# A change to a kernel

A Trainium2 kernel in raw Bass. Each change is traced through the code before it is run; then its result is given, and at the end why.

## The inputs

From the reference program:

~~~python
D_MODEL = 2048
BATCH = 1
SEQ = 512
DEPTH = 1
CHUNK = 64
N_BRANCH = 4
BRANCH_W = D_MODEL // 4
GMLP_BLOCK = 128
GMLP_GROUPS = 4
GMLP_GW = BRANCH_W // GMLP_GROUPS
HEAD_DIM = 64
N_Q_HEADS = BRANCH_W // HEAD_DIM
N_KV_HEADS = 2
Q_PER_KV = N_Q_HEADS // N_KV_HEADS
WINDOW = 128
WIN_CHUNKS = WINDOW // CHUNK
POOL_WINDOWS = (2, 4, 8, 16)
POOL_GROUPS = 4
POOL_GW = BRANCH_W // POOL_GROUPS
POOL_OUT_GW = D_MODEL // POOL_GROUPS
CONV_W = 31
D_FF = -(-8 * D_MODEL // (3 * 256)) * 256
IN_A = 2 * BRANCH_W
IN_B_Q = N_Q_HEADS * HEAD_DIM
IN_B_KV = N_KV_HEADS * HEAD_DIM
IN_B = IN_B_Q + 2 * IN_B_KV
IN_C = BRANCH_W
IN_D = 2 * BRANCH_W
D_IN = IN_A + IN_B + IN_C + IN_D
NEG = float(np.finfo(np.float32).min)
kernel_name = "hybrid_gated_parallel_mixers_chunk_causal"
_drawn_inputs = setup_inputs
def setup_inputs(seed: int = 0) -> dict:
    key = jax.random.key(seed)
    ks = jax.random.split(key, 32)
    L, D = DEPTH, D_MODEL
    def nrm(k, shape, scale):
        return jax.random.normal(k, shape, jnp.float32) * scale
    def gain(k, shape):
        return 1.0 + nrm(k, shape, 0.05)
    return {
        "x": nrm(ks[0], (BATCH, SEQ, D), 1.0),
        "norm_mix_pre": gain(ks[1], (L, D)),
        "norm_mix_post": gain(ks[2], (L, D)),
        "norm_ffn_pre": gain(ks[3], (L, D)),
        "norm_ffn_post": gain(ks[4], (L, D)),
        "w_in": nrm(ks[5], (L, D, D_IN), D ** -0.5),
        "a_vnorm_g": gain(ks[6], (L, BRANCH_W)),
        "a_vnorm_b": nrm(ks[7], (L, BRANCH_W), 0.02),
        "a_w_s": nrm(ks[8], (L, GMLP_GROUPS, GMLP_BLOCK, GMLP_BLOCK), GMLP_BLOCK ** -0.5),
        "a_b_s": gain(ks[9], (L, GMLP_GROUPS, GMLP_BLOCK)),
        "a_w_out": nrm(ks[10], (L, BRANCH_W, D), BRANCH_W ** -0.5),
        "b_sinks": nrm(ks[11], (L, N_Q_HEADS), 0.5),
        "b_w_out": nrm(ks[12], (L, BRANCH_W, D), BRANCH_W ** -0.5),
        "c_w_map": nrm(ks[13], (L, POOL_GROUPS, POOL_GW, POOL_OUT_GW), POOL_GW ** -0.5),
        "c_scale": gain(ks[14], (L, D)),
        "d_w_dw": nrm(ks[15], (L, CONV_W, BRANCH_W), CONV_W ** -0.5),
        "d_b_dw": nrm(ks[16], (L, BRANCH_W), 0.02),
        "d_ln_g": gain(ks[17], (L, BRANCH_W)),
        "d_ln_b": nrm(ks[18], (L, BRANCH_W), 0.02),
        "d_w_out": nrm(ks[19], (L, BRANCH_W, D), BRANCH_W ** -0.5),
        "w_gate": nrm(ks[20], (L, N_BRANCH, D, D), D ** -0.5),
        "b_gate": nrm(ks[21], (L, N_BRANCH, D), 0.02),
        "w_o": nrm(ks[22], (L, D, D), D ** -0.5),
        "w_ffn_in": nrm(ks[23], (L, D, 2 * D_FF), D ** -0.5),
        "w_ffn_out": nrm(ks[24], (L, D_FF, D), D_FF ** -0.5),
    }
def setup_inputs(seed=0):
    import zlib
    import numpy as np
    out = dict(_drawn_inputs(seed))
    spreads = {}
    factors = {'a_vnorm_g': 3.343,
     'a_vnorm_b': 8.0,
     'a_b_s': 3.03,
     'b_sinks': 8.0,
     'd_b_dw': 3.766,
     'd_ln_g': 2.732,
     'd_ln_b': 8.0,
     'b_gate': 8.0}
    for name, (base, spread) in spreads.items():
        noise = np.random.default_rng([zlib.crc32(name.encode()), seed]).standard_normal(out[name].shape)
        drawn = base * np.exp(spread * noise) if base else spread * noise
        out[name] = __import__('jax').numpy.asarray(drawn.astype(out[name].dtype))
    for name, factor in factors.items():
        out[name] = (out[name] * factor).astype(out[name].dtype)
    return out
~~~

## The kernel

This version passes the check below. Parts that the changes do not touch are left out, as marked.

~~~python
from contextlib import ExitStack
import numpy as np
import concourse.bass as bass
from concourse import mybir
F32 = mybir.dt.float32
F16 = mybir.dt.float16
I32 = mybir.dt.int32
ALU = mybir.AluOpType
ACT = mybir.ActivationFunctionType
AX = mybir.AxisListType
P = 128
D = 2048
S = 512
HS = S // 2
KT = D // P
KP = KT // 2
BW = 512
BT = BW // P
# ... lines 19 to 34 left out
FFN_BANK = (0, 2, 4, 0)
WSCALE = 256.0
UNSCALE = 1.0 / WSCALE
UW = KP * P
STAGES, RING = 8, 4
SU = 7
N_IN = 13
PAIRS = KT // 2
C_D, C_B, C_AV, C_AU, C_C = 0, 4, 7, 9, 11
BRANCHES = (3, 1, 0, 2)
PLAIN_O, PLAIN_FFN = 2, 4
# ... lines 46 to 53 left out
E_UNIT = [O_UNIT[c] - 1 for c in range(PAIRS - 4, PAIRS)]
# ... lines 55 to 57 left out
U_END = U_X + SU * NX
# ... lines 59 to 62 left out
E_G, E_O = N_IN, N_IN + 4
E_F = E_O + PAIRS
UNIT_AT, UNIT_W, UNIT_SUMS, FREED = [], [], [], []
# ... lines 66 to 71 left out
def strassen_units(cs, width=UW, order=range(7)):
# ... lines 73 to 110 left out
DONE = [None] * U_END
FIRST_FFN = [(E_UNIT + [U_F + i for i in range(4)])[n] for n in (0, 4, 1, 5, 2, 3, 6, 7)]
for n, u in enumerate([u for u in range(U_F) if u not in E_UNIT] + FIRST_FFN + list(range(U_F + 4, U_END))):
    DONE[u] = n + 1
RING_UNITS = [u for u in range(U_END) if u not in E_UNIT]
WSLOT, WPREV = {u: n % RING for n, u in enumerate(RING_UNITS)}, dict(zip(RING_UNITS[RING:], RING_UNITS))
V_PRE, V_POST, V_FPRE, V_FPOST, V_CS = 0, KT, 2 * KT, 3 * KT, 4 * KT
V_BG = 5 * KT
V_DW = V_BG + 4 * KT
V_DB = V_DW + CONV_W * BT
V_LG = V_DB + BT
V_LB = V_LG + BT
NV = V_LB + BT
# ... lines 124 to 129 stand in the diff
    def up(self):
        self.n += 1
        return self.n
    def now(self):
        return self.n
def at(base, per_turn=0, turn=None):
    return base if turn is None else turn * per_turn + base
def block_program(nc, x, w_in, w_gate, w_branch, w_c, w_o, w_ffn_in, w_ffn_out, vecs_d, rows_d, ws_d,
                  out, x2_spill, t_spill, y_spill):
    with ExitStack() as ctx:
        def sb(name, shape, dt):
            return ctx.enter_context(nc.sbuf_tensor(name, shape, dt))
        def sem(name):
            return ctx.enter_context(nc.semaphore(name))
        K2 = KT * S
        b2 = BT * S
        stage = sb("stage", [P, STAGES, UW], F32)
        wq = sb("wq", [P, RING, 2, UW], F16)
        region_t = sb("region_t", [P, K2], F32)
        region_f = sb("region_f", [P, K2 + K2 + K2 // 2 + K2], F32)
        work = sb("work", [P, 2304], F32)
        vecs = sb("vecs", [P, NV], F32)
# ... lines 152 to 157 left out
        rinv_sb = sb("rinv_sb", [P, S], F32)
        std = sb("std", [P, S], F32)
# ... lines 160 to 166 left out
        def view(region, start, n, dt, pattern=None, **sizes):
            v = region[:, start:start + n]
            if dt != F32:
                v = v.bitcast(dt)
            return v.rearrange(pattern, **sizes) if pattern else v
        H, O, E, X = 0, K2, 2 * K2, 2 * K2 + K2 // 2
# ... lines 173 to 179 left out
        a_v = view(region_f, O, b2, F32, "p (k s) -> p k s", k=BT)
        key = view(region_f, O + 2 * b2, S, F16, "p (l s) -> p l s", l=2)
        val = view(region_f, O + 2 * b2 + S, S, F32)
# ... lines 183 to 188 left out
        E_UP = E + NR + BT * P + 2 * P
        sig1_0 = view(region_f, E_UP, S, F32)
# ... lines 191 to 193 left out
        x_in = view(region_f, X, K2, F32, "p (k s) -> p k s", k=KT)
        conv = view(region_f, X, b2, F32, "p (k s) -> p k s", k=BT)
        c_x = conv
        prob_t = view(region_f, X + b2, b2, F16, "p (u l m q) -> p u l m q", u=2, l=2, m=2)
        sig0_0 = view(region_f, X + b2 + HS, S, F32)
        t_h = view(region_f, O + 2 * b2, 4 * S, F32, "p (u q s) -> p u q s", u=2, q=4)
        a_vn = view(region_f, X + 2 * b2, b2, F32, "p (m c) -> p m c", m=NB)
        a_u = view(region_f, X + 3 * b2, b2, F32, "p (k s) -> p k s", k=BT)
        merged = view(region_f, X, K2, F16, SET, **set_sizes)
        h2 = merged
        f = view(region_f, 0, FP * 3 * HS, F16, "p (i q l s) -> p i q l s", i=FP, q=3, l=2)
        FREE = FP * 3 * HS
        f_pair = [view(region_f, FREE + j * 5 * HS, 5 * HS, F32, "p (q s) -> p q s", q=5) for j in range(2)]
# ... lines 207 to 213 stand in the diff
        tset = view(region_t, 0, K2, F16, "p (q i l s) -> p q i l s", q=4, i=KP, l=2)
        ffn = view(region_f, 0, K2, F32, "p (k s) -> p k s", k=KT)
        x2b = view(region_t, 0, K2, F32, "p (h k s) -> p h k s", h=2, k=KT)
        squares = view(work, 0, 4 * S, F32, "p (u s) -> p u s", u=4)
        copies = view(work, 0, 3 * HS, F32, "p (u s) -> p u s", u=3)
        cb = view(work, 3 * HS, 2 * S, F32, "p (t s) -> p t s", t=2)
        o_square = view(work, 3 * HS + 2 * S, S, F32)
# ... lines 221 to 232 left out
        psum = ctx.enter_context(nc.psum_tensor("psum", [P, 8, S], F32))
        rinv = psum[:, 6, :]
# ... lines 235 to 237 left out
        vecs_landed, rows_landed, ws_landed = sem("vecs_landed"), sem("rows_landed"), sem("ws_landed")
# ... lines 239 to 243 left out
        t_back = [[sem(f"t_back{p}_{q}") for q in range(4)] for p in range(3)]
        consts_ready, ident_zero, ident_ready, posi_ready = (
            sem("consts_ready"), sem("ident_zero"), sem("ident_ready"), sem("posi_ready"))
        cs_ready, wst_masked = sem("cs_ready"), sem("wst_masked")
        hi_ready, lo_ready, sums_made, unit_done = sem("hi_ready"), sem("lo_ready"), sem("sums_made"), sem("unit_done")
        copied, c_read, sig_ready, sig_used = sem("copied"), sem("c_read"), sem("sig_ready"), sem("sig_used")
        t_made, t_hi, t_lo, v_made = sem("t_made"), sem("t_hi"), sem("t_lo"), sem("v_made")
        evicted0, evicted1 = sem("evicted0"), sem("evicted1")
# ... lines 252 to 258 stand in the diff
            sem(n) for n in ("conv_done", "mean_done", "centered", "csq_ready", "var_done",
                             "cstd_ready", "cnorm_ready", "silu_ready", "d_hi", "d_lo"))
        vt_done, vt_ready, s_done, s_used, s_shift, exp_ready, prob_ready, pt_done, pt_ready = (
            sem(n) for n in ("vt_done", "vt_ready", "s_done", "s_used", "s_shift", "exp_ready",
                             "prob_ready", "pt_done", "pt_ready"))
        pv_done, b_hi, b_lo = sem("pv_done"), sem("b_hi"), sem("b_lo")
        qk_lo, vt_lo, pt_lo = sem("qk_lo"), sem("vt_lo"), sem("pt_lo")
# ... lines 266 to 270 left out
        y_used, merged_ready, m_hi, m_lo = (
            sem(n) for n in ("y_used", "merged_ready", "m_hi", "m_lo"))
# ... lines 273 to 286 left out
        def tile_set(s, k):
            return s[:, :, k % 2, k // 2, :, :]
        block = ctx.enter_context(nc.Block())
        @block.sync
        def _(sp):
            def load(q, src, width=UW):
                if PREV[q] is not None:
                    sp.wait_ge(lo_ready, FREED[PREV[q]])
                sp.dma_start(stage[:, SLOT[q], 0:width], src).then_inc(landed[SLOT[q]], 16)
# ... lines 296 to 302 stand in the diff
            for q in range(8, 4 * N_IN):
                load(q, w_in[q])
            q = 4 * N_IN
            for jj in range(PAIRS):
                for j, b in enumerate(BRANCHES):
                    for i in range(4):
                        load(q + i, w_gate[jj, j, i])
# ... lines 310 to 427 left out
        def _(pool):
# ... lines 429 to 443 left out
            pool.wait_ge(ident_ready, 1)
            pool.wait_ge(posi_ready, 1)
# ... lines 446 to 452 stand in the diff
            for g in range(BT):
                if g >= 2:
                    pool.wait_ge(win_used, g - 1)
                src = c_x[:, g, :]
                for k in range(g + 1):
                    d = 1 << k
                    dst = squares[:, 2 * (g % 2) + (g - k) % 2, :]
                    nc.gpsimd.tensor_copy(dst[:, 0:d], src[:, 0:d]).then_inc(pool_step, 1)
                    step.up()
                    last = nc.gpsimd.tensor_tensor(dst[:, d:S], src[:, d:S], src[:, 0:S - d], ALU.add)
                    last.then_inc(pool_step, 1)
                    pool.wait_ge(pool_step, step.up())
                    src = dst
# ... lines 466 to 494 left out
            for i, first, n, half in POOL_ADDS:
                pool.wait_ge(y_scaled, i + 1)
                some = x2_part(first, n, half)
                nc.gpsimd.tensor_tensor(some, some, part(ffn, first, n, half), ALU.add).then_inc(y_pool, 1)
        @block.scalar
        def _(act):
            def hi(u):
                q = UNIT_AT[u]
                if UNIT_SUMS[u]:
                    act.wait_ge(sums_made, UNIT_SUMS[u])
                else:
                    act.wait_ge(landed[SLOT[q]], LANDS[q])
                if u in E_UNIT:
                    dst = wq_e[:, E_UNIT.index(u), 0, 0:UNIT_W[u]]
                elif 4 <= u < 8:
                    dst = wq_t[:, u - 4, 0, 0:UNIT_W[u]]
                else:
                    dst = wq[:, WSLOT[u], 0, 0:UNIT_W[u]]
                    if u >= RING:
                        act.wait_ge(unit_done, DONE[WPREV[u]])
                nc.scalar.activation(dst, stage[:, SLOT[q], 0:UNIT_W[u]], ACT.Copy, scale=WSCALE).then_inc(hi_ready, 1)
            def hi_chunk(n):
                for q in range(4 * n, 4 * n + 4):
                    act.wait_ge(landed[q % STAGES], 16 * (q // STAGES + 1))
# ... lines 519 to 530 stand in the diff
            def norm_root(i, src, done, value, eps=RMS_EPS):
                act.wait_ge(done, value)
                nc.scalar.activation(rms[:, i, :], src, ACT.Sqrt, scale=1.0 / D, bias=eps).then_inc(rms_ready, 1)
            def load_sqrt_table():
# ... lines 535 to 553 stand in the diff
                nc.scalar.activation(prob[:, u % 2, :, lo_key:], prob[:, u % 2, :, lo_key:], ACT.Exp).then_inc(exp_ready, 1)
                nc.scalar.activation(smax[:, 1, :], smax[:, 1, :], ACT.Exp).then_inc(exp_ready, 1)
            def evict_prob_t(u):
# ... lines 557 to 560 left out
                nc.scalar.activation(prob_t[:, u % 2, 0, m0:, :], psum[:, 4 + m0:6, :], ACT.Copy).then_inc(pt_ready, 1)
# ... lines 562 to 567 left out
            def tasks(k):
# ... lines 569 to 583 left out
                if k in (18, 19):
                    act.wait_ge(cnorm_ready, 1)
                    for i in range(2 * (k - 18), 2 * (k - 18) + 2):
                        nc.scalar.activation(conv[:, i, :], conv[:, i, :], ACT.Silu,
                                             scale=vecs[:, V_LG + i:V_LG + i + 1],
                                             bias=vecs[:, V_LB + i:V_LB + i + 1]).then_inc(silu_ready, 1)
                if k == 19:
                    act.wait_ge(silu_ready, BT)
                    nc.scalar.activation(d_out[:, :, 0, :], conv[:, :, :], ACT.Copy).then_inc(d_hi, 1)
                if k == 25:
                    act.wait_ge(lnvar_ready, NB)
                    nc.scalar.activation(lnrs[:, :], lnmv[:, :, 1], ACT.Sqrt, bias=LN_EPS).then_inc(lnstd_ready, 1)
                if k == 29:
                    act.wait_ge(au_ready, BT)
                    nc.scalar.activation(a_out[:, :, 0, :], a_u[:, :, :], ACT.Copy).then_inc(a_hi, 1)
                if k == 32:
# ... lines 600 to 634 stand in the diff
                act.wait_ge(t_made, i + 1)
                nc.scalar.activation(tset[:, :, i, 0, :], t_h[:, i % 2], ACT.Copy).then_inc(t_hi, 1)
            def first_gate(j):
# ... lines 638 to 656 stand in the diff
                hi(u + 8)
            for j in range(4):
                first_gate(j)
            def merged_high(jj):
                act.wait_ge(merged_ready, jj + 1)
                for t in range(2):
                    nc.scalar.activation(merged[:, :, t, jj, 0, :], acc[:, t, :].rearrange("p (h s) -> p h s", h=2),
                                         ACT.Copy).then_inc(m_hi, 1)
            def keep_product(u, cs, i):
                act.wait_ge(unit_done, DONE[u])
# ... lines 667 to 669 left out
            def gate(jj, j):
                b, u, cs = BRANCHES[j], U_G + GU * (jj - 1) + (SU + 1) * j, CS_G + 4 * (jj - 1) + j
                col = V_BG + b * KT + 2 * jj
# ... lines 673 to 679 left out
                hi(u + 7)
# ... lines 681 to 691 stand in the diff
                    gate(jj, j)
            def t_high_merged(i):
                act.wait_ge(t_made, KP + i + 1)
                nc.scalar.activation(tset[:, :, i, 0, :], t_m[i % 3], ACT.Copy).then_inc(t_hi, 1)
            act.wait_ge(unit_done, DONE[U_O - 4])
# ... lines 697 to 699 left out
            def norm_tile(u, dst, gain, j, sums):
# ... lines 701 to 705 left out
                nc.scalar.activation(dst[:, j, :], psum[:, t, :], ACT.Copy,
                                     scale=vecs[:, gain + j:gain + j + 1]).then_inc(evicted1 if t else evicted0, 1)
# ... lines 708 to 919 left out
        def _(dve):
            step, adds = Count(), Count()
            V = nc.vector
            def lo(u):
                q, w = UNIT_AT[u], UNIT_W[u]
                if u in E_UNIT:
                    slot = wq_e[:, E_UNIT.index(u)]
                elif 4 <= u < 8:
                    slot = wq_t[:, u - 4]
                else:
                    slot = wq[:, WSLOT[u]]
                dve.wait_ge(hi_ready, u + 1)
                V.scalar_tensor_tensor(out=slot[:, 1, 0:w], in0=stage[:, SLOT[q], 0:w], scalar=WSCALE,
                                       in1=slot[:, 0, 0:w], op0=ALU.mult, op1=ALU.subtract).then_inc(lo_ready, 1)
            def lo_chunk(n):
                slots = wq_t if n % 2 else wq
                dve.wait_ge(hi_ready, 4 * n + 4)
                V.scalar_tensor_tensor(out=slots[:, :, 1, :], in0=stage[:, 4 * (n % 2):4 * (n % 2) + 4, :], scalar=WSCALE,
                                       in1=slots[:, :, 0, :], op0=ALU.mult, op1=ALU.subtract).then_inc(lo_ready, 4)
# ... lines 939 to 992 left out
            dve.wait_ge(dve_step, step.now())
            V.reciprocal(poolfix[:, :, :], poolfix[:, :, :]).then_inc(dve_step, 1)
            dve.wait_ge(dve_step, step.up())
            for g, w in enumerate(POOL_WINDOWS):
                ins = V.tensor_scalar(poolfix[:, g, :], poolfix[:, g, :], float(w), None, ALU.mult)
# ... lines 998 to 1034 stand in the diff
                keys = 2 * P - k0
                pu = prob[:, u % 2, :, k0:]
# ... lines 1037 to 1040 left out
                bank = psum[:, 2:4, :].rearrange("p b (k j) -> p (b k) j", k=2)[:, :, k0:]
# ... lines 1042 to 1059 left out
                V.tensor_tensor(smax[:, 2, :], smax[:, 2, :], smax[:, 1, :], ALU.add).then_inc(dve_step, 1)
# ... lines 1061 to 1063 left out
                V.reciprocal(smax[:, 3, :], smax[:, 2, :]).then_inc(dve_step, 1)
                dve.wait_ge(dve_step, step.up())
# ... lines 1066 to 1076 stand in the diff
                                ALU.subtract).then_inc(vt_lo, 1)
            def probs_low(u):
                m0 = 0 if u >= 2 else 1
                dve.wait_ge(pt_ready, u + 1)
                V.tensor_tensor(prob_t[:, u % 2, 1, m0:, :], psum[:, 4 + m0:6, :], prob_t[:, u % 2, 0, m0:, :],
                                ALU.subtract).then_inc(pt_lo, 1)
# ... lines 1083 to 1113 left out
            def tasks(k):
# ... lines 1115 to 1166 left out
                if k == 30:
                    dve.wait_ge(a_hi, 1)
                    V.tensor_tensor(a_out[:, :, 1, :], a_u[:, :, :], a_out[:, :, 0, :], ALU.subtract).then_inc(a_lo, 1)
                if k in (27, 31):
                    for g, w in list(enumerate(POOL_WINDOWS))[0 if k == 27 else 2:2 if k == 27 else 4]:
                        dve.wait_ge(win_ready, g + 1)
                        V.scalar_tensor_tensor(out=c_x[:, g, :], in0=squares[:, 2 * (g % 2), :], scalar=1.0 / w,
                                               in1=c_x[:, g, :], op0=ALU.mult, op1=ALU.subtract).then_inc(win_used, 1)
# ... lines 1175 to 1194 stand in the diff
                i = 2 * (4 * jj + j)
                dve.wait_ge(unit_done, DONE[y_unit])
                if j == 0 and jj >= 1:
                    dve.wait_ge(m_lo, 2 * jj)
                for t in range(2):
                    c = V_CS + 2 * jj + t
                    scale = vecs[:, c:c + 1] if BRANCHES[j] == 2 else UNSCALE
# ... lines 1202 to 1234 left out
            for j in range(4):
                B, k = U_G0 + 5 * j, 2 * (N_IN + j)
                tasks(k)
                lo(B + 4)
# ... lines 1239 to 1241 left out
                    make_s3(U_G, 0)
                lo(B + 5)
# ... lines 1244 to 1249 stand in the diff
                    h_sums(3 * j + 2)
                if j < 3:
                    h_t_low(3 * j + 1)
                else:
                    make_s2(U_G, 0)
                    make_s1(U_G, 0)
# ... lines 1256 to 1264 stand in the diff
                dve.wait_ge(m_lo, 2 * i + 2)
                if i >= 3:
                    dve.wait_ge(t_lo, KP + i - 2)
                V.tensor_tensor(t.rearrange("p (h r) s -> p h r s", h=2), merged[:, :, :, i, 0, :], merged[:, :, :, i, 1, :],
                                ALU.add).then_inc(dve_step, 1)
                dve.wait_ge(dve_step, step.up())
# ... lines 1271 to 1276 stand in the diff
                lo(u + 4)
                lo(u + 5)
# ... lines 1279 to 1282 left out
                if following:
                    make_s3(*following)
# ... lines 1285 to 1295 stand in the diff
                if j == 1 and 3 <= jj < 6:
                    m_sums(jj - 3)
                lo(u + 11)
                dve.wait_ge(sig_ready, 2 * cs + 2)
                merge(jj, j, u + SU, (cb[:, 0, :], cb[:, 1, :]))
# ... lines 1301 to 1435 left out
            def x_low(i):
                t_low(i, t_ffn[:, i % 2], 2 * KP + i + 1)
# ... lines 1438 to 1631 left out
        def _(pe):
            mm = nc.tensor.matmul
            def three(bank, w, w_at, x_hi, x_lo, start, stop):
                to = psum[:, bank, :]
                if len(x_hi.shape) == 3:
                    to = to.rearrange("p (h s) -> p h s", h=2)
                mm(to, w[:, 0, w_at:w_at + P], x_hi, start=start, stop=False)
                mm(to, w[:, 0, w_at:w_at + P], x_lo, start=False, stop=False)
                return mm(to, w[:, 1, w_at:w_at + P], x_hi, start=False, stop=stop)
# ... lines 1641 to 1662 left out
            def keep_clock(n):
                for _ in range(n):
                    mm(psum[:, 4, 0:P], ones[:, :], ident[:, :], start=True, stop=True)
# ... lines 1666 to 1679 left out
            def gather_others(half):
                some = slice(2 * half, 2 * half + 2)
# ... lines 1682 to 1692 left out
            def spread_half(half):
                pe.wait_ge(irms_ready, 5 - half)
                for m in (2 * half, 2 * half + 1):
                    last = mm(psum[:, RINV_BANK[half], m * P:m * P + P], irms[:, 3, m:m + 1].to_broadcast([P, P]), ident[:, :],
# ... lines 1697 to 1706 stand in the diff
                                  skip_group_check=True)
                last.then_inc(sum_ready, 1)
            def spread(i, bank=6):
                pe.wait_ge(irms_ready, i + 1)
                for m in range(NB):
                    last = mm(psum[:, bank, m * P:m * P + P], irms[:, i, m:m + 1].to_broadcast([P, P]), ident[:, :],
                              start=True, stop=True)
                last.then_inc(rinv_ready, 1)
            def first_chunk():
                for k in range(KT):
                    if k % 4 == 0:
                        pe.wait_ge(lo_ready, k // 4 + 1)
                    pe.wait_ge(h_lo, k + 1)
                    xk = tile_set(h, k)
                    for t in range(2):
# ... lines 1722 to 1727 stand in the diff
                for k, c in ([(k, c) for k in range(FFN_TURNS) for c in range(2)] +
                             [(k, c) for c in range(2) for k in range(FFN_TURNS, KT)]):
                    if c == 0:
                        pe.wait_ge(h_lo, KT + k + 1)
                    if k % 4 == 0:
                        pe.wait_ge(lo_ready, (U_F + k // 4 if c else E_UNIT[k // 4]) + 1)
                    xk = tile_set(h2, k)
# ... lines 1735 to 1746 left out
            def scores(u):
# ... lines 1748 to 1752 left out
                for p in range(4):
                    to = psum[:, 2 + p // 2, (p % 2) * 2 * P + k0:(p % 2) * 2 * P + 2 * P]
# ... lines 1755 to 1786 left out
            def tasks(k):
# ... lines 1788 to 1807 left out
                    heads(k - 18)
# ... lines 1809 to 1815 stand in the diff
                    for i in range(BT):
                        last = nc.tensor.transpose(psum[:, 7, i * P:i * P + P], a_v[:, i, m * P:m * P + P], ident[:, :])
# ... lines 1818 to 1826 left out
            def branch(u, j, g):
                b = BRANCHES[j]
                src, kts = ((a_out, BT), (b_out, BT), (c_out, 1), (d_out, BT))[b]
# ... lines 1830 to 1838 left out
            def strassen(s, u, cs, first=False, units=0, chunks=0, turn=None):
# ... lines 1840 to 1854 left out
                pe.wait_ge(lo_ready, at(u + 5, units, turn))
                pe.wait_ge(copied, at(3 * cs + 2, 3 * chunks, turn))
                product(u + 4, Q1, lambda i: tset[:, 0, i], False)
                pe.wait_ge(lo_ready, at(u + 6, units, turn))
                product(u + 5, Q4, lambda i: s[:, 1, 1, i], True)
                pe.wait_ge(lo_ready, at(u + 7, units, turn))
                pe.wait_ge(c_read, at(3 * cs + 1, 3 * chunks, turn))
# ... lines 1862 to 1884 stand in the diff
                u, n = U_G0 + 5 * j, N_IN + j
                pe.wait_ge(evicted0, E_G + j)
                plain_tile(u, 0, h, wq)
                tasks(2 * n + 1)
                pe.wait_ge(evicted1, E_G + j)
# ... lines 1890 to 2049 left out
    w_in = np.concatenate([_by_k(proj[:, order[:2 * P]]), _halves(proj[:, order[2 * P:]])]).reshape(-1, P, UW)
# ... lines 2051 to 2069 left out
    vecs = np.concatenate([by_tile(a[n][0]) for n in (
        "norm_mix_pre", "norm_mix_post", "norm_ffn_pre", "norm_ffn_post", "c_scale", "b_gate",
        "d_w_dw", "d_b_dw", "d_ln_g", "d_ln_b")], axis=1)
# ... lines 2073 to 2089 left out
~~~

## The check

Each version is built for the chip and then run in the instruction-level simulator with its race detector on. The run must end, and the outputs must be finite and agree with the reference within bounds. A version can fail by a data race, a semaphore race, a deadlock, NaN or inf, wrong values, a read of memory that it has not written, or a refusal by the build. The simulator fills memory that was never written with NaN and refuses most reads of bytes that still belong to an earlier tile. The race detector takes semaphore waits and drains, with what follows from them, as order. Queue order serves between TensorE's matmuls and transposes, except in the row-tile case below; on another engine it does not order a compute instruction's write after an earlier compute instruction's read, whatever the distance. It also counts as data races, when nothing orders them, two engines on one PSUM bank and 32-partition quadrant, reads included; two matmuls from different row tiles of one tiling mode into one bank and quadrant; and two Pool instructions in which different Q7 cores both read or both write the same 16 partitions, the cores being counted from each operand's start partition. A wait on an engine's compute instruction covers its earlier compute instructions. Most reads of SBUF or PSUM bytes last written under another tensor's name are refused, padding included.

## Change 1, to the kernel above

~~~diff
--- before.py
+++ after.py
@@ -124,6 +124,7 @@
 R_VG, R_VB, R_BS, R_SK = 0, BW, 2 * BW, 3 * BW
 NR = 3 * BW + 8
 HALF0, HALF1 = slice(0, 64), slice(64, 128)
+SQ_SLOT = (0, 1, 2, 3, 1, 2, 3, 1)
 class Count:
     def __init__(self):
         self.n = 0
@@ -207,7 +208,7 @@
         f_sums = view(region_f, FREE + 10 * HS, 4 * HS, F16, "p (q l s) -> p q l s", q=4, l=2)
         f_sums_words = view(region_f, FREE + 10 * HS, 4 * HS, F32, "p (q s) -> p q s", q=4)
         spare = stage[:, 1:4, :].rearrange("p u n -> p (u n)")
-        x_squares = view(region_t, 0, K2, F32, "p (k s) -> p k s", k=KT)
+        x_squares = view(region_t, 0, 2 * b2, F32, "p (u k s) -> p u k s", u=4, k=2)
         query = view(region_t, 0, b2, F16, "p (k l s) -> p k l s", k=BT, l=2)
         prob = view(region_t, b2, b2, F32, "p (u k j) -> p u k j", u=2, k=4)
         wq_t = view(region_t, 2 * b2, 2 * b2, F16, "p (u l n) -> p u l n", u=4, l=2)
@@ -252,7 +253,8 @@
         x_squared, sq_ready, sq_used = sem("x_squared"), sem("sq_ready"), sem("sq_used")
         sum_ready, rms_ready, rinv_ready = sem("sum_ready"), sem("rms_ready"), sem("rinv_ready")
         irms_ready, rinv_copied = sem("irms_ready"), sem("rinv_copied")
-        xr_ready, h_hi, h_lo = sem("xr_ready"), sem("h_hi"), sem("h_lo")
+        h_hi, h_lo, rinv_scaled = sem("h_hi"), sem("h_lo"), sem("rinv_scaled")
+        gate_open, qk_hi, gelu_ready, gate_scaled = sem("gate_open"), sem("qk_hi"), sem("gelu_ready"), sem("gate_scaled")
         mix_scaled = sem("mix_scaled")
         glu_ready = sem("glu_ready")
         conv_done, mean_done, centered, csq_ready, var_done, cstd_ready, cnorm_ready, silu_ready, d_hi, d_lo = (
@@ -296,7 +298,9 @@
             sp.dma_start(vecs[:, :], vecs_d).then_inc(vecs_landed, 16)
             for i in range(PAIRS):
                 sp.dma_start(x_in[:, 2 * i:2 * i + 2, :], x[:, 2 * i:2 * i + 2, :]).then_inc(x_landed[i], 16)
-            for q in range(8):
+                if i % 2 == 0:
+                    load(i // 2, w_in[i // 2])
+            for q in range(4, 8):
                 load(q, w_in[q])
             sp.dma_start(rows, rows_d.partition_broadcast(P)).then_inc(rows_landed, 16)
             sp.dma_start(wst, ws_d).then_inc(ws_landed, 16)
@@ -446,7 +450,7 @@
             nc.gpsimd.memset(wst[HALF1, :, 0:CHUNK], 0.0).then_inc(wst_masked, 1)
             pool.wait_ge(wst_masked, 1)
             for i in range(BT):
-                pool.wait_ge(evicted1, i + 1)
+                pool.wait_ge(gate_open, i + 1)
                 nc.gpsimd.tensor_tensor(glu[:, i, :], squares[:, 2 * (i % 2), :], squares[:, 2 * (i % 2) + 1, :],
                                         ALU.mult).then_inc(glu_ready, 1)
             pool.wait_ge(evicted1, C_C + 2)
@@ -519,12 +523,6 @@
                 act.wait_ge(unit_done, DONE[4 * (n - 2) + 3])
                 dst = (wq_t if n % 2 else wq)[:, :, 0, :]
                 nc.scalar.activation(dst, stage[:, 4 * (n % 2):4 * (n % 2) + 4, :], ACT.Copy, scale=WSCALE).then_inc(hi_ready, 4)
-            def evict0(u, dst, func=ACT.Identity, **kw):
-                act.wait_ge(unit_done, DONE[u])
-                nc.scalar.activation(dst, psum[:, 0, :], func, scale=UNSCALE, **kw).then_inc(evicted0, 1)
-            def evict1(u, dst, func=ACT.Identity, **kw):
-                act.wait_ge(unit_done, DONE[u])
-                nc.scalar.activation(dst, psum[:, 1, :], func, scale=UNSCALE, **kw).then_inc(evicted1, 1)
             def mean_root(src, n, eps, done, value, ready):
                 act.wait_ge(done, value)
                 nc.scalar.activation(std[:, :], src, ACT.Sqrt, scale=1.0 / n, bias=eps).then_inc(ready, 1)
@@ -535,19 +533,39 @@
                 nc.scalar.activation(warm[:, :], ones[:, 0:1], ACT.Sqrt).then_inc(act_step, 1)
             act.wait_ge(consts_ready, 1)
             load_sqrt_table()
-            for b in range(PAIRS):
+            act.wait_ge(vecs_landed, 16)
+            def x_high(b):
                 act.wait_ge(x_landed[b], 16)
-                for k, n in ((2 * b, 2),) if b < PAIRS - 1 else ((KT - 2, 1), (KT - 1, 1)):
-                    nc.scalar.activation(x_squares[:, k:k + n, :], x_in[:, k:k + n, :], ACT.Square).then_inc(x_squared, 1)
-            for u in range(3):
+                for k in (2 * b, 2 * b + 1):
+                    nc.scalar.activation(tile_set(h, k)[:, :, 0, :], x_in[:, k, :].rearrange("p (h s) -> p h s", h=2),
+                                         ACT.Copy, scale=vecs[:, V_PRE + k:V_PRE + k + 1]).then_inc(h_hi, 1)
+            def x_square(b):
+                if b >= 4:
+                    act.wait_ge(sq_used, b - 3)
+                nc.scalar.activation(x_squares[:, SQ_SLOT[b], :, :], x_in[:, 2 * b:2 * b + 2, :], ACT.Square).then_inc(x_squared, 1)
+            x_high(0)
+            hi(0)
+            x_high(1)
+            x_square(0)
+            x_high(2)
+            hi(1)
+            x_square(1)
+            x_high(3)
+            x_square(2)
+            x_high(4)
+            hi(2)
+            x_high(5)
+            x_square(3)
+            x_high(6)
+            hi(3)
+            x_high(7)
+            x_square(4)
+            hi(4)
+            for b in range(5, PAIRS):
+                x_square(b)
+            for u in range(5, 8):
                 hi(u)
             norm_root(0, psum[:, 7, 0:NB], sum_ready, 1)
-            for k in range(KT):
-                if k == 12:
-                    hi(3)
-                act.wait_ge(xr_ready, k + 1 if k < 2 else 2 * (k // 2) + 2)
-                nc.scalar.activation(tile_set(h, k)[:, :, 0, :], squares[:, k % 4, :].rearrange("p (h s) -> p h s", h=2),
-                                     ACT.Copy, scale=vecs[:, V_PRE + k:V_PRE + k + 1]).then_inc(h_hi, 1)
             def exp_part(u):
                 act.wait_ge(s_shift, u + 1)
                 lo_key = 0 if u >= 2 else P
@@ -600,35 +618,34 @@
                     act.wait_ge(win_used, BT)
                     act.wait_ge(t_lo, KP)
                     nc.scalar.activation(c_out[:, :, 0, :], c_x[:, :, :], ACT.Copy).then_inc(c_hi, 1)
-            def evictions(n):
+            def finish(n, t):
+                if C_B + 2 < n < C_C or n < C_B + 3 and (n >= C_B or t):
+                    act.wait_ge(evicted1 if t else evicted0, n + 1)
                 if n < C_B:
-                    if n >= 2:
-                        act.wait_ge(glu_ready, n - 1)
-                    return [(squares[:, 2 * (n % 2), :], ACT.Identity), (squares[:, 2 * (n % 2) + 1, :], ACT.Sigmoid)]
-                if n < C_B + 2:
-                    return [(query[:, 2 * (n - C_B) + t, 0, :], ACT.Identity) for t in range(2)]
-                if n == C_B + 2:
-                    return [(key[:, 0, :], ACT.Identity), (val, ACT.Identity)]
-                if n < C_C:
+                    if t:
+                        gate_in = squares[:, 2 * (n % 2) + 1, :]
+                        nc.scalar.activation(gate_in, gate_in, ACT.Sigmoid).then_inc(gate_open, 1)
+                elif n < C_B + 3:
+                    i = 2 * (n - C_B) + t
+                    if i <= BT:
+                        dst = query[:, i, 0, :] if i < BT else key[:, 0, :]
+                        nc.scalar.activation(dst, squares[:, i % BT, :], ACT.Copy).then_inc(qk_hi, 1)
+                elif n < C_C:
                     dst, i = (a_v, n - C_AV) if n < C_AU else (a_u, n - C_AU)
-                    return [(dst[:, 2 * i + t, :], ACT.Gelu) for t in range(2)]
-                if n == C_C:
-                    act.wait_ge(d_lo, 1)
-                return [(c_x[:, 2 * (n - C_C) + t, :], ACT.Identity) for t in range(2)]
-            for n in range(N_IN):
-                if n == 0:
-                    for u in range(4, 8):
-                        hi(u)
-                elif n + 1 < N_IN:
+                    tile = dst[:, 2 * i + t, :]
+                    nc.scalar.activation(tile, tile, ACT.Gelu).then_inc(gelu_ready, 1)
+            hi_chunk(2)
+            finish(0, 1)
+            for n in range(1, N_IN):
+                if 2 <= n < N_IN - 1:
                     hi_chunk(n + 1)
                 tasks(2 * n)
-                to = evictions(n)
-                evict0(4 * n + (3 if n == 0 else 1), *to[0])
+                finish(n, 0)
                 if n + 1 == N_IN:
                     hi(U_G0)
                     hi(U_G0 + 1)
                 tasks(2 * n + 1)
-                evict1(4 * n + 3, *to[1])
+                finish(n, 1)
             hi(U_G0 + 2)
             hi(U_G0 + 3)
             def t_high(i):
@@ -638,19 +655,17 @@
                 b, u, k = BRANCHES[j], U_G0 + 5 * j, 2 * (N_IN + j)
                 tasks(k)
                 hi(u + 4)
-                if j == 1:
-                    act.wait_ge(y_used, 2)
-                elif j >= 2:
-                    act.wait_ge(sig_used, 2 * (j - 1))
                 col = V_BG + b * KT
-                evict0(u + 1, sig0_0, ACT.Sigmoid, bias=vecs[:, col:col + 1])
+                act.wait_ge(evicted0, E_G + j + 1)
+                nc.scalar.activation(sig0_0, sig0_0, ACT.Sigmoid, bias=vecs[:, col:col + 1]).then_inc(gate_open, 1)
                 hi(u + 5)
                 if j < 3:
                     t_high(3 * j)
                     t_high(3 * j + 1)
                 tasks(k + 1)
                 hi(u + 6)
-                evict1(u + 3, sig1_0, ACT.Sigmoid, bias=vecs[:, col + 1:col + 2])
+                act.wait_ge(evicted1, E_G + j + 1)
+                nc.scalar.activation(sig1_0, sig1_0, ACT.Sigmoid, bias=vecs[:, col + 1:col + 2]).then_inc(gate_open, 1)
                 hi(u + 7)
                 if j < 2:
                     t_high(3 * j + 2)
@@ -681,11 +696,11 @@
                 keep_product(u + 4, cs, 2)
                 hi(u + 8)
                 hi(u + 9)
-                act.wait_ge(c_read, 3 * cs + 2)
-                nc.scalar.activation(cb[:, 1, :], cb[:, 1, :], ACT.Sigmoid, scale=UNSCALE, bias=vecs[:, col + 1:col + 2]).then_inc(sig_ready, 1)
+                act.wait_ge(gate_scaled, 2 * cs + 1)
+                nc.scalar.activation(cb[:, 1, :], cb[:, 1, :], ACT.Sigmoid, bias=vecs[:, col + 1:col + 2]).then_inc(sig_ready, 1)
                 hi(u + 10)
-                act.wait_ge(c_read, 3 * cs + 3)
-                nc.scalar.activation(cb[:, 0, :], cb[:, 0, :], ACT.Sigmoid, scale=UNSCALE, bias=vecs[:, col:col + 1]).then_inc(sig_ready, 1)
+                act.wait_ge(gate_scaled, 2 * cs + 2)
+                nc.scalar.activation(cb[:, 0, :], cb[:, 0, :], ACT.Sigmoid, bias=vecs[:, col:col + 1]).then_inc(sig_ready, 1)
                 hi(u + 11)
             for jj in range(1, PAIRS):
                 for j in range(4):
@@ -998,37 +1013,68 @@
                 ins.then_inc(dve_step if g < 3 else posi_ready, 1)
                 if g < 3:
                     step.up()
-            dve.wait_ge(x_squared, 1)
-            for b in range(1, PAIRS - 1):
+            def x_low(b):
+                for k in (2 * b, 2 * b + 1):
+                    dve.wait_ge(h_hi, k + 1)
+                    hk = tile_set(h, k)
+                    V.scalar_tensor_tensor(out=hk[:, :, 1, :], in0=x_in[:, k, :].rearrange("p (h s) -> p h s", h=2),
+                                           scalar=vecs[:, V_PRE + k:V_PRE + k + 1], in1=hk[:, :, 0, :],
+                                           op0=ALU.mult, op1=ALU.subtract).then_inc(h_lo, 1)
+            def add_squares(b):
                 dve.wait_ge(x_squared, b + 1)
-                V.tensor_tensor(x_squares[:, 0:2, :], x_squares[:, 0:2, :], x_squares[:, 2 * b:2 * b + 2, :],
+                if b >= 2:
+                    dve.wait_ge(sq_used, b - 1)
+                V.tensor_tensor(x_squares[:, 0, :, :], x_squares[:, 0, :, :], x_squares[:, SQ_SLOT[b], :, :],
                                 ALU.add).then_inc(sq_used, 1)
-                dve.wait_ge(sq_used, b)
-            V.tensor_tensor(std[:, :], x_squares[:, 0, :], x_squares[:, 1, :], ALU.add).then_inc(sq_used, 1)
-            def scaled(k, n):
-                if k >= 4:
-                    dve.wait_ge(h_lo, k - 2)
-                V.tensor_tensor(squares[:, k % 4:k % 4 + n, :], x_in[:, k:k + n, :],
-                                rinv.unsqueeze(1).to_broadcast([P, n, S]), ALU.mult).then_inc(xr_ready, n)
+            x_low(0)
             lo(0)
+            x_low(1)
+            x_low(2)
             lo(1)
+            x_low(3)
+            add_squares(1)
+            x_low(4)
+            lo(2)
+            add_squares(2)
+            x_low(5)
+            x_low(6)
+            lo(3)
+            x_low(7)
+            add_squares(3)
+            lo(4)
+            for b in range(4, PAIRS - 1):
+                add_squares(b)
+            dve.wait_ge(sq_used, PAIRS - 2)
+            V.tensor_tensor(std[:, :], x_squares[:, 0, 0, :], x_squares[:, 0, 1, :], ALU.add).then_inc(sq_used, 1)
+            for u in range(5, 8):
+                lo(u)
             inverse_root(1)
-            lo(2)
-            scaled(0, 1)
-            scaled(1, 1)
-            for k in range(KT):
-                if k % 2 == 0 and 0 < k < KT - 2:
-                    scaled(k + 2, 2)
-                dve.wait_ge(xr_ready, 2 * (k // 2) + 2)
-                dve.wait_ge(h_hi, k + 1)
-                hk = tile_set(h, k)
-                V.scalar_tensor_tensor(out=hk[:, :, 1, :], in0=squares[:, k % 4, :].rearrange("p (h s) -> p h s", h=2),
-                                       scalar=vecs[:, V_PRE + k:V_PRE + k + 1], in1=hk[:, :, 0, :],
-                                       op0=ALU.mult, op1=ALU.subtract).then_inc(h_lo, 1)
-                if k == 0:
-                    scaled(2, 2)
-                if k == 11:
-                    lo(3)
+            V.tensor_scalar(rinv_sb[:, :], rinv, UNSCALE, None, ALU.mult).then_inc(rinv_scaled, 1)
+            dve.wait_ge(rinv_scaled, 1)
+            def scale_out(bank, dst, done):
+                V.tensor_tensor(dst, psum[:, bank, :], rinv_sb[:, :], ALU.mult).then_inc(done, 1)
+            def evict(n, t):
+                dve.wait_ge(unit_done, DONE[4 * n + (2 * t + 1 if n else 3)])
+                if n < C_B:
+                    if n >= 2:
+                        dve.wait_ge(glu_ready, n - 1)
+                    dst = squares[:, 2 * (n % 2) + t, :]
+                elif 2 * (n - C_B) + t <= BT:
+                    i = 2 * (n - C_B) + t
+                    dve.wait_ge(glu_ready, BT)
+                    if i == BT:
+                        dve.wait_ge(qk_lo, 1)
+                    dst = squares[:, i % BT, :]
+                elif n == C_B + 2:
+                    dst = val
+                elif n < C_C:
+                    dst = a_v[:, 2 * (n - C_AV) + t, :] if n < C_AU else a_u[:, 2 * (n - C_AU) + t, :]
+                else:
+                    dve.wait_ge(d_lo, 1)
+                    dst = c_x[:, 2 * (n - C_C) + t, :]
+                scale_out(t + (2 if n == 1 else 0), dst, evicted1 if t else evicted0)
+            evict(0, 0)
+            evict(0, 1)
             def softmax(u, meanwhile=None):
                 m = u // 2
                 k0 = 0 if m else P
@@ -1066,11 +1112,9 @@
                 V.tensor_tensor(pu, pu, smax[:, 3, :].unsqueeze(2).to_broadcast([P, 4, keys]),
                                 ALU.mult).then_inc(prob_ready, 1)
             def query_low(i):
-                t = i % 2
-                dve.wait_ge(evicted1 if t else evicted0, C_B + i // 2 + 1)
+                dve.wait_ge(qk_hi, i + 1)
                 dst = query[:, i, :, :] if i < BT else key
-                V.scalar_tensor_tensor(out=dst[:, 1, :], in0=psum[:, t, :], scalar=UNSCALE, in1=dst[:, 0, :],
-                                       op0=ALU.mult, op1=ALU.subtract).then_inc(qk_lo, 1)
+                V.tensor_tensor(dst[:, 1, :], squares[:, i % BT, :], dst[:, 0, :], ALU.subtract).then_inc(qk_lo, 1)
             def values_low():
                 dve.wait_ge(vt_ready, 1)
                 V.tensor_tensor(val_tok[:, 1, :, :], psum[:, 7, :].rearrange("p (m d) -> p m d", m=NB), val_tok[:, 0, :, :],
@@ -1175,20 +1219,22 @@
                 if k == 33:
                     dve.wait_ge(c_hi, 1)
                     V.tensor_tensor(c_out[:, :, 1, :], c_x[:, :, :], c_out[:, :, 0, :], ALU.subtract).then_inc(c_lo, 1)
-            for u in range(4, 8):
-                lo(u)
             for n in range(1, N_IN):
+                if n == 1:
+                    lo_chunk(2)
                 tasks(2 * n)
-                if n + 1 < N_IN:
-                    lo_chunk(n + 1)
-                    if n >= C_B and 2 * (n - C_B) <= BT:
-                        query_low(2 * (n - C_B))
-                else:
+                if n > C_B and 2 * (n - C_B) - 1 < BT:
+                    query_low(2 * (n - C_B) - 1)
+                if n == N_IN - 1:
                     lo(U_G0)
                     lo(U_G0 + 1)
+                elif n >= 2:
+                    lo_chunk(n + 1)
+                evict(n, 0)
                 tasks(2 * n + 1)
-                if n >= C_B and 2 * (n - C_B) < BT:
-                    query_low(2 * (n - C_B) + 1)
+                if n >= C_B and 2 * (n - C_B) <= BT:
+                    query_low(2 * (n - C_B))
+                evict(n, 1)
             lo(U_G0 + 2)
             lo(U_G0 + 3)
             def merge(jj, j, y_unit, sigs):
@@ -1244,6 +1290,10 @@
                 if j < 3:
                     h_sums(3 * j + 1)
                     h_t_low(3 * j)
+                dve.wait_ge(unit_done, DONE[B + 1])
+                if j:
+                    dve.wait_ge(sig_used, adds.now())
+                scale_out(0, sig0_0, evicted0)
                 tasks(k + 1)
                 lo(B + 6)
                 if j < 2:
@@ -1256,9 +1306,10 @@
                 lo(B + 7)
                 if j < 2:
                     h_t_low(3 * j + 2)
+                dve.wait_ge(unit_done, DONE[B + 3])
+                scale_out(1, sig1_0, evicted1)
                 lo(B + 8)
-                dve.wait_ge(evicted0, E_G + j + 1)
-                dve.wait_ge(evicted1, E_G + j + 1)
+                dve.wait_ge(gate_open, BT + 2 * j + 2)
                 merge(0, j, B + 4, (sig0_0, sig1_0))
             def m_sums(i):
                 t = t_m[i % 3]
@@ -1271,6 +1322,9 @@
                 sum_halves(t)
             def m_t_low(i):
                 t_low(i, t_m[i % 3], KP + i + 1)
+            def scale_gate(t, made):
+                dve.wait_ge(c_read, made)
+                V.tensor_tensor(cb[:, t, :], cb[:, t, :], rinv_sb[:, :], ALU.mult).then_inc(gate_scaled, 1)
             def gate(jj, j):
                 u, cs = U_G + GU * (jj - 1) + (SU + 1) * j, CS_G + 4 * (jj - 1) + j
                 following = (u + SU + 1, cs + 1) if cs + 1 < CS_O else None
@@ -1285,11 +1339,13 @@
                 lo(u + 7)
                 dve.wait_ge(sig_used, adds.now())
                 c22_c21(u, cs)
+                scale_gate(1, 3 * cs + 2)
                 lo(u + 8)
                 lo(u + 9)
                 if following:
                     make_s2(*following)
                 c12_c11(u, cs)
+                scale_gate(0, 3 * cs + 3)
                 if following:
                     make_s1(*following)
                 lo(u + 10)
@@ -1697,10 +1753,9 @@
                               start=True, stop=True)
                 last.then_inc(rinv_ready, 1)
             def first_sums():
-                for n, src in enumerate((x_squares[:, KT - 2, :], x_squares[:, KT - 1, :], std)):
-                    if n < 2:
-                        pe.wait_ge(x_squared, PAIRS + n)
-                    else:
+                pe.wait_ge(x_squared, PAIRS)
+                for n, src in enumerate((x_squares[:, SQ_SLOT[PAIRS - 1], 0, :], x_squares[:, SQ_SLOT[PAIRS - 1], 1, :], std)):
+                    if n == 2:
                         pe.wait_ge(sq_used, PAIRS - 1)
                     for m in range(NB):
                         last = mm(psum[:, 7, m:m + 1], src[:, m * P:m * P + P], ones[:, 0:1], start=n + m == 0, stop=n == 2,
@@ -1722,6 +1777,22 @@
                         last = three(t, wq[:, k // 4], (2 * (k % 4) + t) * P, xk[:, :, 0, :], xk[:, :, 1, :], k == 0, k == KT - 1)
                     if k % 4 == 3:
                         last.then_inc(unit_done, 1)
+            def second_chunk():
+                def some(u, t, tiles):
+                    pe.wait_ge(lo_ready, u + 1)
+                    for i in tiles:
+                        k = 2 * i + u % 2
+                        xk = tile_set(h, k)
+                        last = three(2 + t, wq_t[:, WSLOT[u]], i * P, xk[:, :, 0, :], xk[:, :, 1, :], k == 0, k == KT - 1)
+                    if tiles[-1] == KP - 1:
+                        last.then_inc(unit_done, 1)
+                some(4, 0, range(3))
+                first_sums()
+                some(4, 0, range(3, KP))
+                spread(0)
+                some(5, 0, range(KP))
+                some(6, 1, range(KP))
+                some(7, 1, range(KP))
             def first_ffn_chunks():
                 pe.wait_ge(evicted0, E_F)
                 pe.wait_ge(evicted1, E_F)
@@ -1809,7 +1880,7 @@
                 if 0 <= k - 21 < NB:
                     m = k - 21
                     if m == 0:
-                        pe.wait_ge(evicted1, C_AV + 2)
+                        pe.wait_ge(gelu_ready, BT)
                         pe.wait_ge(vt_lo, 1)
                     else:
                         pe.wait_ge(av_used, m)
@@ -1862,23 +1933,17 @@
                 product(u + 6, Q3, lambda i: s[:, 0, 1, i], False)
             pe.wait_ge(consts_ready, 4)
             pe.wait_ge(ident_ready, 1)
-            for b in range(2, PAIRS - 2):
-                pe.wait_ge(sq_used, b)
-                keep_clock(4)
-            first_sums()
-            spread(0)
-            keep_clock(6)
+            keep_clock(14)
+            pe.wait_ge(h_hi, 1)
+            keep_clock(4)
             first_chunk()
-            for n in range(1, N_IN):
+            second_chunk()
+            for n in range(2, N_IN):
                 slots = wq_t if n % 2 else wq
-                pe.wait_ge(evicted0, n)
-                if C_B < n <= C_B + 3:
-                    pe.wait_ge(qk_lo, 2 * (n - C_B) - 1)
+                pe.wait_ge(evicted0, n if n > 2 else 1)
                 plain_tile(4 * n, 0, h, slots)
                 tasks(2 * n + 1)
-                pe.wait_ge(evicted1, n)
-                if C_B < n <= C_B + 2:
-                    pe.wait_ge(qk_lo, 2 * (n - C_B))
+                pe.wait_ge(evicted1, n if n > 2 else 1)
                 plain_tile(4 * n + 2, 1, h, slots)
                 tasks(2 * n + 2)
             for j in range(4):
~~~

### Trace

1. The hunks in order.
   - `SQ_SLOT` is new. `x_squares` shrinks to four slots of two tiles in region_t[0, 4096).
   - Semaphore `xr_ready` goes. `rinv_scaled`, `gate_open`, `qk_hi`, `gelu_ready` and `gate_scaled` come.
   - SP interleaves weight loads 0 to 3 with the x loads.
   - Pool waits `gate_open` for glu.
   - ACT loses `evict0`/`evict1`, makes h from unnormalised x, squares in slots, and gets `finish`.
   - ACT's first gates wait on `evicted0`/`evicted1`, and its later gates wait on `gate_scaled`.
   - DVE gets `x_low`, `add_squares`, `rinv_sb`, `scale_out`, `evict`, a new `query_low`, a reordered input loop, `scale_out` in the first gates, and `scale_gate`.
   - PE gets a new `first_sums`, `second_chunk` (banks 2 and 3), a `gelu_ready` wait, and a loop from n = 2 with fewer waits.

2. Space: b2 = 2048, so `x_squares` has 4·2·512 = 4096 words and ends at 2·b2, where `wq_t` starts. Early hi(4..7) therefore do not touch the squares. Loads of q < 8 have no PREV, so their order is free.

3. Are square slots overwritten too early?
   - Block 4 goes to slot 1, last used by block 1. `wait_ge(sq_used, b - 3)` is 1, posted by add_squares(1).
   - Block 5 waits 2 for slot 2, and block 6 waits 3 for slot 3.
   - Block 7 reuses slot 1 after block 4 and waits 4, which is add_squares(4).
   - PE reads slot 1 after `x_squared` 8, and std after `sq_used` 7: six adds plus the std add. The counts match.

4. Can the start stall?
   - ACT first depends on DVE at x_square(4), for `sq_used` 1. DVE reaches add_squares(1) after x_low(3), which needs h_hi 8 from x_high(3), already issued by ACT.
   - x_square(7) needs add_squares(4). That follows lo(4), and hi(4) is ahead of it on ACT.
   - PE runs the first chunk, some(4, range(3)), the sums, more of unit 4, then spread(0). The root and reciprocal need only `sum_ready`.
   - No cycle here.

5. second_chunk: unit 4 takes k = 0, 2, ..., 14 and unit 5 takes k = 1, ..., 15, with start at 0 and stop at 15, in bank 2. Units 6 and 7 do the same in bank 3. WSLOT of 4..7 is 0..3, the `wq_t` slots hi wrote. The first call ends at tile 2, so it posts no extra `unit_done`. Sums use bank 7 and the spread bank 6, so no open group is cleared. The packing by `_halves` is left out.

6. DVE reads `rinv` right after inverse_root(1), whose body is left out. The former `scaled` also read it with only lo(2) between, and lo waits just on `hi_ready`, so the wait for the spread has to be inside inverse_root. Multiplying by `rinv_sb` = rinv·UNSCALE restores both the norm and the weight scale. h is linear in it, and the biases are added afterwards.

7. Bank reuse: n = 2 waits `evicted0` 1 (bank 0 from chunk 0). n = 3 waits 3, which is evict(2, 0) and also covers chunk 1's reads of banks 2 and 3. Whether the left-out PE tasks(3) and (4) held work cannot be seen.

8. Squares as query staging: evict(4, 0) waits glu_ready 4. i = 4 returns to slot 0 after `qk_lo` 1, itself after the ACT copy (`qk_hi` 1). The order of query_low is 0, 1, 2, 3, 4, so the `qk_hi` counts fit. PE's n = 7 `evicted1` wait of 7 covers query_low(4).

9. Gelu is now in place on ACT after DVE's eviction. a_v is read after `gelu_ready` 4. For a_u, the last Gelu is at ACT n = 10, while `lnstd_ready` comes from ACT's tasks(25). A wait on the latter covers the Gelu, and the a_u product comes later in the branch.

10. The first gates, j = 0, B = u = U_G0, taking both queues by hand. Before this loop ACT has issued hi up to U_G0 + 3. Then:
   - ACT: `tasks(k)`, `hi(u + 4)`, `act.wait_ge(evicted0, E_G + j + 1)`, Sigmoid, and only then `hi(u + 5)`.
   - DVE: `tasks(k)`, `lo(B + 4)`, left-out lines, `lo(B + 5)`, h_sums and h_t_low(3j), then `dve.wait_ge(unit_done, DONE[B + 1])` and `scale_out(0, sig0_0, evicted0)`.

   What does `lo(B + 5)` need? Its first instruction is `dve.wait_ge(hi_ready, u + 1)`, here B + 6. ACT's `hi` and `hi_chunk` calls posted one per unit for units 0 to B + 4 (`hi_chunk` four at once), so the count is B + 5. The missing one is hi(u + 5), behind ACT's wait for `evicted0` = 14.

11. Can another instruction supply evicted0 = 14? The input loop gives 13 (n = 0..12). The fourteenth is this `scale_out(0, ...)`, which sits behind `lo(B + 5)` on the same DVE queue. ACT no longer posts this semaphore at this point, because its evict0 is removed. In the earlier code ACT needed only `unit_done` from PE, so hi(u + 5) could follow. Now ACT waits for DVE and DVE waits for ACT. The left-out DVE lines stand before `lo(B + 5)`, and the lines from hi(u + 4) to hi(u + 5) are all printed.

12. A second crossing is in the same place: `h_t_low(3 * j)` uses `t_high(3 * j)`, also behind ACT's wait. The t = 1 half repeats the shape: DVE has `lo(B + 7)` before `scale_out(1, sig1_0, evicted1)`, while ACT has `hi(u + 7)` after its wait on `evicted1`. PE cannot help, since it posts neither semaphore.

13. Later gates: scale_gate(1) comes before lo(u + 8), and hi(u + 8) and hi(u + 9) are ahead of ACT's wait. scale_gate(0) comes before lo(u + 10). `gate_scaled` reaches 2cs + 1 and then 2cs + 2. This part would run.

14. At j = 1 sig0_0 is rewritten by DVE with `adds.now()` perhaps 0 after the first merge. The t_hi wait in h_t_low(3) looks sufficient, as ACT needs a t_made posted later, though those bodies are left out.

15. Weighing: the start, the sums and the input chunks close on printed waits. The cycle in steps 10 and 11 is independent of timing and met at the first gate with j = 0. No certain race precedes it. The forecast is a hang, with ACT on `evicted0` >= 14 and DVE on `hi_ready` >= U_G0 + 6.

Verdict before the run: it deadlocks (chance of passing: 4 in 100).

### Result

The version deadlocked.

~~~text
DeadlockException: Deadlock detected!
simulate(): machine quiescent with 24 timeline(s) still parked — deadlock:
  core 0 I-12226: parked on SemWait { wait: SyncWait { sync_type: semaphore, id: 161, ant_name: Some("evicted0"), wait_mode: sem_ge_imm, wait_value: Some(14), wait_reg: None }, receive_overhead_ns: 12 }
  core 0 I-1263: parked on SemWait { wait: SyncWait { sync_type: semaphore, id: 215, ant_name: Some("win_used"), wait_mode: sem_ge_imm, wait_value: Some(1), wait_reg: None }, receive_overhead_ns: 35 }
  core 0 I-1691: parked on SemWait { wait: SyncWait { sync_type: semaphore, id: 161, ant_name: Some("evicted0"), wait_mode: sem_ge_imm, wait_value: Some(14), wait_reg: None }, receive_overhead_ns: 8 }
  core 0 I-186: parked on SemWait { wait: SyncWait { sync_type: semaphore, id: 150, ant_name: Some("lo_ready"), wait_mode: sem_ge_imm, wait_value: Some(58), wait_reg: None }, receive_overhead_ns: 0 }
  core 0 I-5958: parked on SemWait { wait: SyncWait { sync_type: semaphore, id: 149, ant_name: Some("hi_ready"), wait_mode: sem_ge_imm, wait_value: Some(58), wait_reg: None }, receive_overhead_ns: 7 }
[cut]
~~~

## Trying a fix

Steps 10 to 12 found it. The message's `evicted0` 14 is E_G + 1 with j = 0, and `hi_ready` 58 is U_G0 + 6 with U_G0 = 52. The patch lifts the conversions and `t_high` calls above ACT's waits in both halves.

~~~diff
--- before.py
+++ after.py
@@ -657,17 +657,17 @@
                 hi(u + 4)
                 col = V_BG + b * KT
-                act.wait_ge(evicted0, E_G + j + 1)
-                nc.scalar.activation(sig0_0, sig0_0, ACT.Sigmoid, bias=vecs[:, col:col + 1]).then_inc(gate_open, 1)
                 hi(u + 5)
                 if j < 3:
                     t_high(3 * j)
                     t_high(3 * j + 1)
+                act.wait_ge(evicted0, E_G + j + 1)
+                nc.scalar.activation(sig0_0, sig0_0, ACT.Sigmoid, bias=vecs[:, col:col + 1]).then_inc(gate_open, 1)
                 tasks(k + 1)
                 hi(u + 6)
-                act.wait_ge(evicted1, E_G + j + 1)
-                nc.scalar.activation(sig1_0, sig1_0, ACT.Sigmoid, bias=vecs[:, col + 1:col + 2]).then_inc(gate_open, 1)
                 hi(u + 7)
                 if j < 2:
                     t_high(3 * j + 2)
+                act.wait_ge(evicted1, E_G + j + 1)
+                nc.scalar.activation(sig1_0, sig1_0, ACT.Sigmoid, bias=vecs[:, col + 1:col + 2]).then_inc(gate_open, 1)
                 hi(u + 8)
             for j in range(4):
~~~

Everything DVE needs from ACT before each `scale_out` now precedes ACT's wait for it. The lifted `hi(u + 5)` and `hi(u + 7)` themselves wait `unit_done` of u + 1 and u + 3, so the `tset` writes stay ordered after the same PE work. Counts are unchanged. The risk is what the hang hid: a left-out writer of `rinv_sb`, or a race on `cb` in the later gates. That leaves a fair chance of passing. Chance of passing: 77 in 100.

The patched version passed the check.

The run confirms that the cycle is gone and no further fault shows in the simulator; the patched version was not run on a chip. The patch cures the fault and keeps the whole change, adding no wait or count. It gives up the place of both Sigmoids ahead of the conversions and `t_high` calls. By the printed lines, moving `t_high(3 * j + 1)` was not needed, since `h_t_low(3 * j)` stands before DVE's first `scale_out` and `h_t_low(3 * j + 1)` stands after it. This takes it that `h_sums(3 * j + 1)`, whose body is left out, does not wait for that call. No run tested either half alone.

## Why change 1 failed

The deciding rule comes from the code: a wait blocks everything later on its own queue, so two posts on two queues must not each stand behind a wait for the other. Here `hi_ready` 58 stands behind ACT's wait for `evicted0` 14, and `evicted0` 14 stands behind DVE's wait for `hi_ready` 58. Before the change, the waits inside ACT's `evict0` and `evict1` were only for PE's `unit_done`, and at j = 0 none of the printed waits between `hi(u + 4)` and `hi(u + 5)` was for DVE; the waits on `y_used` and `sig_used` stood there only from j = 1 on. A chip would hang as well, since the Trainium skill's page on debugging hangs names unsatisfiable semaphore waits as a cause.

The trace in hindsight. The verdict and the forecast of a hang were right; steps 10 and 11 decided it. The message shows both waited values, while the counts reached, 57 and 13, come from the code. Step 12's further crossings were real and not reached in the failing run, and the patched version removes them. Step 12 did not name `h_t_low(3 * j + 2)` against `t_high(3 * j + 2)`, which the patch also moves. Steps 6 and 14 leaned on left-out bodies (`inverse_root`, the merge and t-tile helpers), and step 7 left PE's skipped tasks open. The patched version keeps those lines and passes, which settles these doubts for the simulator.

To carry over. When an eviction moves from one engine to another and the first engine now waits for it, list what each queue issues before its wait and before its post, and check that neither needs an instruction behind the other's wait.
